# A change to a kernel

A Trainium2 kernel in Tile. Each change is traced through the code before it is run; then its result is given, and at the end why.

## The inputs

From the reference program:

~~~python
D_MODEL = 1024
BATCH = 1
SEQ = 256
DEPTH = 2
DIFF_QK_DIM = 64
DIFF_V_DIM = 2 * DIFF_QK_DIM
N_DIFF_HEADS = (D_MODEL // 2) // DIFF_V_DIM
DIFF_WIDTH = N_DIFF_HEADS * DIFF_V_DIM
SG_GROUP_DIM = 128
N_SG_GROUPS = (D_MODEL // 2) // SG_GROUP_DIM
SG_WIDTH = N_SG_GROUPS * SG_GROUP_DIM
MIX_WIDTH = DIFF_WIDTH + SG_WIDTH
CHUNK = 128
QK_COLS = N_DIFF_HEADS * 2 * DIFF_QK_DIM
IN_COLS = 2 * QK_COLS + DIFF_WIDTH + 2 * SG_WIDTH
ROPE_THETA = 10000.0
Q_BLOCK = 128
N_EXPERT_GROUPS = 4
EXPERTS_PER_GROUP = 8
N_EXPERTS = N_EXPERT_GROUPS * EXPERTS_PER_GROUP
TOP_K_IN_GROUP = 2
D_EXPERT = 512
DEEPNORM_ALPHA = (2.0 * DEPTH) ** 0.25
DEEPNORM_BETA = (8.0 * DEPTH) ** -0.25
LN_EPS = 1e-5
ADA_SCALE = 0.1
kernel_name = "hymba_diffattn_sgmlp_hmoe_deepnorm"
~~~

The reference program's inputs, by name, type and shape:

~~~text
x: float32 [1, 256, 1024]
c: float32 [1, 1024]
w_ada: float32 [2, 1024, 6144]
b_ada: float32 [2, 6144]
w_in: float32 [2, 1024, 2560]
lambda_q1: float32 [2, 64]
lambda_k1: float32 [2, 64]
lambda_q2: float32 [2, 64]
lambda_k2: float32 [2, 64]
subln_g: float32 [2, 128]
sg_ln_g: float32 [2, 4, 128]
sg_ln_b: float32 [2, 4, 128]
w_spatial: float32 [2, 4, 128, 128]
b_spatial: float32 [2, 4, 128]
w_out: float32 [2, 1024, 1024]
ln1_g: float32 [2, 1024]
ln1_b: float32 [2, 1024]
w_group: float32 [2, 1024, 4]
b_group: float32 [2, 4]
w_router: float32 [2, 4, 1024, 8]
b_router: float32 [2, 4, 8]
w_gate: float32 [2, 32, 1024, 512]
w_up: float32 [2, 32, 1024, 512]
w_down: float32 [2, 32, 512, 1024]
ln2_g: float32 [2, 1024]
ln2_b: float32 [2, 1024]
~~~

## The kernel

This version passes the check below. Parts that the changes do not touch are left out, as marked.

~~~python
import math
from contextlib import ExitStack
import concourse.bass as bass
import concourse.tile as tile
from concourse import mybir
from concourse._compat import with_exitstack
F32 = mybir.dt.float32
BF16 = mybir.dt.bfloat16
I32 = mybir.dt.int32
AF = mybir.ActivationFunctionType
ALU = mybir.AluOpType
AX = mybir.AxisListType
PSUM = bass.MemoryType.PSUM
P = 128
SLOTS = 64
RING = 16
EPS = 1e-5
LNEXP = "natural_log_exp_and_others"
OFF = 1024.0
@with_exitstack
def kernel_body(
    ctx: ExitStack,
    tc: tile.TileContext,
    x, c, w_ada, b_ada, w_in, lambda_q1, lambda_k1, lambda_q2, lambda_k2, subln_g,
    sg_ln_g, sg_ln_b, w_spatial, b_spatial, w_out, ln1_g, ln1_b, w_group, b_group,
    w_router, b_router, w_gate, w_up, w_down, ln2_g, ln2_b, rope_cos, rope_sin,
    out,
):
    nc = tc.nc
    V, S, G, T = nc.vector, nc.scalar, nc.gpsimd, nc.tensor
    L = w_in.shape[0]
    D = x.shape[2]
    NT = x.shape[1]
    NTC = NT // P
    KD = D // P
    DE = w_gate.shape[3]
    KF = DE // P
    NE = w_gate.shape[1]
    NG = w_group.shape[2]
    EG = NE // NG
    NQ = NE // 4
    H = 4
    ALPHA = (2.0 * L) ** 0.25
    HALF = D // 2
    ctx.enter_context(tc.manual_schedule())
    ring = ctx.enter_context(tc.tile_pool(name="ring", bufs=RING))
    const = ctx.enter_context(tc.tile_pool(name="const", bufs=1))
    small = ctx.enter_context(tc.tile_pool(name="small", bufs=2))
    rows = ctx.enter_context(tc.tile_pool(name="rows", bufs=2))
    pa = ctx.enter_context(tc.tile_pool(name="pa", bufs=2, space=PSUM))
    py = ctx.enter_context(tc.tile_pool(name="py", bufs=2, space=PSUM))
    pm = ctx.enter_context(tc.tile_pool(name="pm", bufs=2, space=PSUM))
    stream = []
    def add(key, src):
        stream.append((key, src))
    def add_k(keys_srcs):
        for hf in range(2):
            for key, w in keys_srcs:
                add(key + (hf,), w.rearrange("(p k) f -> p k f", k=KD)[:, 4 * hf:4 * hf + 4, :])
    def add_ada(l, qs):
        add_k([(("ada", l, q), w_ada[l][:, q * 512:(q + 1) * 512]) for q in qs])
    def add_in(l, secs):
        for s in secs:
            add_k([(("in", l, s), w_in[l][:, s * 512:(s + 1) * 512])])
    def add_out(l):
        for hf in (1, 0):
            for h in range(2):
                add(("out", l, h, hf), w_out[l][hf * 512:(hf + 1) * 512, h * 512:(h + 1) * 512]
                    .rearrange("(k p) f -> p k f", p=P))
    def add_experts(l):
        for e in range(0, NE, 2):
            for nm, w in (("gate", w_gate), ("up", w_up)):
                add_k([((nm, l, e + j), w[l, e + j]) for j in (0, 1)])
            for h in range(2):
                for j in (0, 1):
                    add(("down", l, e + j, h), w_down[l, e + j][:, h * 512:(h + 1) * 512]
                        .rearrange("(k p) f -> p k f", p=P))
    Q_, K_, V_, U_, VS_ = 0, 1, 2, 3, 4
# ... lines 79 to 93 left out
    held = {}
    done_keys = set()
    pos = {"issued": 0, "done": 0}
    def pump(limit=RING):
        while pos["issued"] < len(stream) and pos["issued"] - pos["done"] < limit:
            key, src = stream[pos["issued"]]
            t = ring.tile([P, 4 * 512], F32, tag="w", name="w_" + "_".join(map(str, key)))
            v = t.rearrange("p (k f) -> p k f", k=4)
            nc.sync.dma_start(v, src)
            held[key] = v
            pos["issued"] += 1
    def done(*keys):
        done_keys.update(keys)
        while pos["done"] < len(stream) and stream[pos["done"]][0] in done_keys:
            held.pop(stream[pos["done"]][0])
            pos["done"] += 1
        pump()
    cT = const.tile([P, KD], F32, name="cT")
    nc.sync.dma_start(cT, c.rearrange("o (p k) -> (o p) k", k=KD))
    X = const.tile([P, NTC, KD, P], F32, name="X")
    hT = const.tile([P, KD, NT], F32, name="hT")
    def Xn(tci, half=None):
        v = X[:, tci] if half is None else X[:, tci, :, half * 64:(half + 1) * 64]
        return v.rearrange("t k p -> t p k")
    badac = const.tile([P, L, 6, KD], F32, name="badac")
    nc.sync.dma_start(badac, b_ada.rearrange("l (s p k) -> p l s k", s=6, k=KD))
    cos = const.tile([P, NTC, 32], F32, name="cos")
    nc.sync.dma_start(cos, rope_cos.rearrange("(c p) f -> p c f", p=P))
    sin = const.tile([P, NTC, 32], F32, name="sin")
# ... lines 123 to 127 left out
    ident = const.tile([P, P], F32, name="ident")
    G.memset(ident, 0.0)
    G.affine_select(ident, ident, pattern=[[-1, P]], base=0, channel_multiplier=1,
                    compare_op=ALU.not_equal, fill=1.0)
    identb = const.tile([P, P], BF16, name="identb")
    V.tensor_copy(identb, ident)
    maskb = const.tile([P, P], BF16, name="maskb")
    G.memset(maskb, 0.0)
    G.affine_select(maskb, maskb, pattern=[[-1, P]], base=0, channel_multiplier=1,
                    compare_op=ALU.is_ge, fill=-3.0e37)
    onesb = const.tile([P, P], BF16, name="onesb")
    G.memset(onesb, 1.0)
    upper = const.tile([P, P], BF16, name="upper")
    G.memset(upper, 1.0)
    G.affine_select(upper, upper, pattern=[[1, P]], base=0, channel_multiplier=-1,
                    compare_op=ALU.is_gt, fill=0.0)
    ones = const.tile([1, P], F32, name="ones")
    G.memset(ones, 1.0)
    iota = const.tile([P, SLOTS], F32, name="iota")
    G.iota(iota, pattern=[[1, SLOTS]], base=-int(OFF), channel_multiplier=0,
           allow_small_or_imprecise_dtypes=True)
    desc = const.tile([P, 8], F32, name="desc")
    G.iota(desc, pattern=[[-1, 8]], base=8, channel_multiplier=0, allow_small_or_imprecise_dtypes=True)
    epsc = const.tile([P, 1], F32, name="epsc")
    G.memset(epsc, EPS)
    dma = G.dma_start
    lncol = const.tile([P, 4, L, KD], F32, name="lncol")
    assert L == 2
    R_LN1G, R_LN1B, R_LN2G, R_LN2B, R_ADA, R_SG, R_BS, NROW = 0, 2, 4, 6, 8, 12, 14, 15
    rw = const.tile([NROW, D], F32, name="rw")
    rws = const.tile([NROW, 1], F32, name="rws")
    G.memset(rws, ALPHA)
    for r in (R_LN2G + L - 1, R_LN2B + L - 1):
        G.affine_select(rws, rws, pattern=[[0, 1]], base=-r, channel_multiplier=1,
                        compare_op=ALU.not_equal, fill=1.0)
    G.affine_select(rws, rws, pattern=[[0, 1]], base=R_ADA - 1, channel_multiplier=-1,
                    compare_op=ALU.is_ge, fill=1.0)
    sublnc = const.tile([P, L], F32, name="sublnc")
    brt = const.tile([NG + NE, L], F32, name="brt")
    selg = const.tile([P, 2], F32, name="selg")
    for i in range(2):
        V.tensor_tensor(selg[:, i:i + 1], ident[:, 64 * i:64 * i + 1], ident[:, 64 * i + 32:64 * i + 33], op=ALU.add)
    wrs = [const.tile([P, KD, NG + NE], F32, name=f"wr{l}") for l in range(L)]
    wTs = [const.tile([P, 4, P], F32, name=f"wT{l}") for l in range(L)]
    lam = const.tile([P, L], F32, name="lam")
    stage = {}
    def lam_init(l):
        return 0.8 - 0.6 * math.exp(-0.3 * l)
    def setup_loads(fp):
        dma(rw[R_LN1G:R_LN1G + L], ln1_g)
        dma(rw[R_LN1B:R_LN1B + L], ln1_b)
        dma(rw[R_LN2G:R_LN2G + L], ln2_g)
        dma(rw[R_LN2B:R_LN2B + L], ln2_b)
        for l in range(L):
            dma(rw[R_ADA + 2 * l:R_ADA + 2 * l + 2], b_ada[l].rearrange("(s d) -> s d", s=6)[2::3])
        dma(rw[R_SG:R_SG + L, 0:512], sg_ln_g.rearrange("l g f -> l (g f)"))
        dma(rw[R_SG:R_SG + L, 512:1024], sg_ln_b.rearrange("l g f -> l (g f)"))
        dma(rw[R_BS:R_BS + 1], b_spatial.rearrange("(o l) g t -> o (l g t)", o=1))
        dma(sublnc, subln_g.rearrange("l (p o) -> p l o", o=1))
        dma(brt[0:NG], b_group.rearrange("l (g o) -> g l o", o=1))
        dma(brt[NG:NG + NE], b_router.rearrange("l g (e o) -> (g e) l o", o=1))
        for i, w in enumerate((ln1_g, ln1_b, ln2_g, ln2_b)):
            dma(lncol[:, i], w.rearrange("l (p k) -> p l k", k=KD))
        lst = fp.tile([1, 2, 512], F32, tag="zv", name="lamst")
        lamv = lst[:, 0, :].rearrange("o (l v f) -> o l v f", l=L, v=4)
        for i, w in enumerate((lambda_q1, lambda_k1, lambda_q2, lambda_k2)):
            dma(lamv[:, :, i, :], w.rearrange("(o l) f -> o l f", o=1))
        stage["lam"] = lst
        for l in range(L):
            wsp = fp.tile([P, 4, P], F32, tag="e", name=f"wsp{l}")
            dma(wsp, w_spatial[l].rearrange("g t s -> t g s"))
            G.affine_select(wsp, wsp, pattern=[[0, 4], [-1, P]], base=0, channel_multiplier=1,
                            compare_op=ALU.is_ge, fill=0.0)
            stage["w", l] = wsp
        for l in range(L):
            st = fp.tile([P, 3 * P], F32, tag="aT", name=f"rst{l}")
            rg = st[:, 0:KD * NG].rearrange("p (k g) -> p k g", g=NG)
            dma(rg, w_group[l].rearrange("(p k) g -> p k g", k=KD))
            G.tensor_copy(wrs[l][:, :, 0:NG], rg)
            rr = st[:, P:P + KD * NE].rearrange("p (g k e) -> p g k e", g=NG, e=EG)
            dma(rr, w_router[l].rearrange("g (p k) e -> p g k e", k=KD))
            G.tensor_copy(wrs[l][:, :, NG:].rearrange("p k (g e) -> p g k e", g=NG), rr)
    def setup_compute():
        for l in range(L):
            wsp = stage.pop(("w", l))
            ps = pm.tile([P, 4, P], F32, tag="m", name=f"wTps{l}")
            for g in range(4):
                T.transpose(ps[:, g, :], wsp[:, g, :], ident)
            V.tensor_copy(wTs[l], ps)
        lst = stage.pop("lam")
        lamv = lst[:, 0, :].rearrange("o (l v f) -> o l v f", l=L, v=4)
        pr = lst[:, 1, 0:L * P].rearrange("o (l v f) -> o l v f", l=L, v=2)
        V.tensor_tensor(pr, lamv[:, :, 0::2, :], lamv[:, :, 1::2, :], op=ALU.mult)
        sm = const.tile([1, L, 2], F32, name="lamsm")
        V.tensor_reduce(sm, pr, axis=AX.X, op=ALU.add)
        ex = const.tile([1, L, 2], F32, name="lamex")
        S.activation(ex, sm, AF.Exp)
        lr = const.tile([1, L], F32, name="lamrow")
        V.tensor_tensor(lr, ex[:, :, 1], ex[:, :, 0], op=ALU.subtract)
        for l in range(L):
            V.tensor_scalar_add(lr[:, l:l + 1], lr[:, l:l + 1], -lam_init(l))
        ps = pm.tile([P, 512], F32, tag="m", name="lamps")
        T.matmul(ps[:, 0:L], ones, lr, start=True, stop=True)
        V.tensor_copy(lam, ps[:, 0:L])
    def spread(ps, r, c0, start, stop):
        T.matmul(ps, ident[0:NROW, r:r + 1].to_broadcast([NROW, P]), rw[:, c0:c0 + 512],
                 start=start, stop=stop)
    csl = const.tile([P, KD], F32, name="csl")
    S.activation(csl, cT, AF.Silu)
    csw = const.tile([P, KD, 32], F32, name="csw")
    V.tensor_copy(csw, csl.unsqueeze(2).to_broadcast([P, KD, 32]))
    S.preload_act_table_set(LNEXP)
    modc = const.tile([P, L, 4, KD], F32, name="modc")
    def ada_add(l, first, raw):
        src = 0 if first == 0 else 3
        V.tensor_tensor(modc[:, l, first:first + 2, :], raw, badac[:, l, src:src + 2, :], op=ALU.add)
    def ada_cols(l, first, base, pool):
        ps = pa.tile([P, 512], F32, tag="a", name=f"ada{l}_{base}")
        for k in range(KD):
            for j in range(4):
                T.matmul(ps[32 * j:32 * j + 32], csw[:, k, :], held["ada", l, base + j, k // 4][:, k % 4, :],
                         start=(k == 0), stop=(k == KD - 1))
            if k % 4 == 3:
                done(*[("ada", l, base + j, k // 4) for j in range(4)])
        r = pool.tile([P, 512], F32, tag="t2", name=f"adar{l}_{first}")
        S.copy(r, ps)
        raw = small.tile([P, 2, KD], F32, tag="adaraw", name=f"adaraw{l}_{first}")
        for k0 in (0, 4):
            tp = pm.tile([64, 4, 2, 2, 32], F32, tag="m", name="adaT")
# ... lines 257 to 262 left out
    def ada_cols_first(l, first, base, pool, x_in):
        raw = small.tile([P, 2, KD], F32, tag="adaraw", name=f"adaraw{l}_{first}")
        for q in range(4):
            ps = pa.tile([P, 512], F32, tag="a", name=f"ada{l}_{base}_{q}")
            for hf in range(2):
                w = held["ada", l, base + q, hf]
                for j in range(4):
                    T.matmul(ps[32 * j:32 * j + 32], csw[:, 4 * hf + j, :], w[:, j, :],
                             start=(hf == 0), stop=(hf == 1))
                done(("ada", l, base + q, hf))
            r = pool.tile([P, 512], F32, tag="t2", name=f"adar{l}_{first}_{q}")
            S.copy(r, ps)
            h = q % 2
            if q == 2:
                x_in()
            for k0 in (0, 4):
                tp = pm.tile([64, 4, 4, 32], F32, tag="m", name="adaT")
                for k in range(4):
                    T.transpose(tp[:, k].rearrange("p j c -> p (j c)"), r[:, k0 + k::KD], ident)
                V.tensor_reduce(raw[64 * h:64 * h + 64, q // 2, k0:k0 + 4], tp[:, :, :, 0], axis=AX.X, op=ALU.add)
        ada_add(l, first, raw)
    def gate_row(l, base, which, pool):
        ps = pa.tile([P, 512], F32, tag="a", name=f"gate{l}_{base}")
        row = ident[0:NROW, R_ADA + 2 * l + which // 3:R_ADA + 2 * l + which // 3 + 1].to_broadcast([NROW, 32])
        for i in range(2):
            T.matmul(ps[64 * i:64 * i + 32], row, rw[:, i * 512:(i + 1) * 512], start=True, stop=False)
        for k in range(0, KD, 2):
            for i in range(2):
                w = held["ada", l, base + i, k // 4]
                for j in range(2):
                    p0 = 64 * i + 32 * j
                    T.matmul(ps[p0:p0 + 32], csw[:, k + j, :], w[:, (k + j) % 4, :],
                             start=(k == 0 and j == 1), stop=(k == KD - 2))
            if k % 4 == 2:
                done(*[("ada", l, base + i, k // 4) for i in range(2)])
        r = pool.tile([P, 512], F32, tag="t2", name=f"gr{l}_{which}")
        S.copy(r, ps)
        full = rows.tile([P, D], F32, tag="row", name=f"gt{l}_{which}")
        for h in range(2):
            ps2 = pm.tile([P, 512], F32, tag="m", name="gtps")
            T.matmul(ps2, selg[:, h:h + 1].to_broadcast([P, P]), r, start=True, stop=True)
            V.tensor_scalar_add(full[:, h * 512:(h + 1) * 512], ps2, 1.0)
        return full
    def rescale_step(h, r, op):
        ps = pm.tile([P, 512], F32, tag="m", name="rsps")
        spread(ps, r, h * 512, True, True)
        for tci in range(NTC):
            V.tensor_tensor(Xn(tci, h), Xn(tci, h), ps.rearrange("t (p k) -> t p k", k=KD), op=op)
    def rescale(rg, rb):
        for h in range(2):
            rescale_step(h, rg, ALU.mult)
            rescale_step(h, rb, ALU.add)
    def affine_cols(l, sub):
        gc = small.tile([P, KD], F32, tag=f"gc{sub}", name=f"gc{l}_{sub}")
        bc = small.tile([P, KD], F32, tag=f"bc{sub}", name=f"bc{l}_{sub}")
        sh, sc = modc[:, l, 2 * sub, :], modc[:, l, 2 * sub + 1, :]
        V.tensor_scalar_add(gc, sc, 1.0)
        if sub == 0 and l == 0:
            V.tensor_copy(bc, sh)
            return gc, bc
        g, b = (lncol[:, 0, l], lncol[:, 1, l]) if sub else (lncol[:, 2, l - 1], lncol[:, 3, l - 1])
        V.tensor_tensor(bc, b, gc, op=ALU.mult)
        V.tensor_tensor(bc, bc, sh, op=ALU.add)
        V.tensor_tensor(gc, gc, g, op=ALU.mult)
        return gc, bc
    def rstd_of(dst, v, scale, shape, nm):
        ve = small.tile(shape, F32, tag="rs_v" + nm, name="rsv")
        V.tensor_scalar(ve, v, scale, EPS, op0=ALU.mult, op1=ALU.add)
        y = small.tile(shape, F32, tag="rs_y" + nm, name="rsy")
        S.activation(y, ve, AF.Ln)
        S.activation(y, y, AF.Exp, scale=-0.5)
        t = small.tile(shape, F32, tag="rs_t" + nm, name="rst")
        if shape[1] == 1:
            V.scalar_tensor_tensor(t, y, ve, y, op0=ALU.mult, op1=ALU.mult)
        else:
            V.tensor_tensor(t, y, y, op=ALU.mult)
            V.tensor_tensor(t, t, ve, op=ALU.mult)
        V.tensor_scalar(t, t, -0.5, 1.5, op0=ALU.mult, op1=ALU.add)
        V.tensor_tensor(dst, y, t, op=ALU.mult)
    def mean_rstd(st):
        mv = small.tile([P, 2], F32, tag="mv", name="mv")
        V.bn_aggr(mv, st)
        rs = small.tile([P, 1], F32, tag="rs", name="rs")
        rstd_of(rs, mv[:, 1:2], 1.0, [P, 1], "ln")
        return mv[:, 0:1], rs
    def normalise(tci):
        st = small.tile([P, 2, 6], F32, tag="bnst", name="bnst")
        flat = X[:, tci].rearrange("t k p -> t (k p)")
        for h in range(2):
            V.bn_stats(st[:, h, :], flat[:, h * 512:(h + 1) * 512])
        mu, rs = mean_rstd(st)
        V.tensor_scalar(flat, flat, mu, rs, op0=ALU.subtract, op1=ALU.mult)
    def normalise_psum(tci, ps):
        st = small.tile([P, 2, 6], F32, tag="bnst", name="bnst")
        for h in range(2):
            V.bn_stats(st[:, h, :], ps[:, h, :])
        mu, rs = mean_rstd(st)
        nm = small.tile([P, 1], F32, tag="nm", name="nm")
        V.scalar_tensor_tensor(nm, mu, -1.0, rs, op0=ALU.mult, op1=ALU.mult)
        S.activation(Xn(tci, 1), ps[:, 1, :].rearrange("t (p k) -> t p k", k=KD), AF.Identity, scale=rs, bias=nm)
        V.tensor_scalar(Xn(tci, 0), ps[:, 0, :].rearrange("t (p k) -> t p k", k=KD), mu, rs,
                        op0=ALU.subtract, op1=ALU.mult)
    def make_hT(gc, bc, tci):
        for kk in range(0, KD, 4):
            ps = pm.tile([P, 4, P], F32, tag="m", name="hTps")
            for k in range(4):
                T.transpose(ps[:, k, :], X[:, tci, kk + k, :], ident)
            for i in range(4):
                k = kk + i
                dst = hT[:, k, tci * P:(tci + 1) * P]
                if i % 2 == 0:
                    V.tensor_scalar(dst, ps[:, i, :], gc[:, k:k + 1], bc[:, k:k + 1], op0=ALU.mult, op1=ALU.add)
                else:
                    S.activation(dst, ps[:, i, :], AF.Identity, scale=gc[:, k:k + 1], bias=bc[:, k:k + 1])
    def section(l, s, tci):
        ps = pa.tile([P, 512], F32, tag="a", name=f"sec{l}_{s}_{tci}")
        for k in range(KD):
            T.matmul(ps, hT[:, k, tci * P:(tci + 1) * P], held["in", l, s, k // 4][:, k % 4, :],
                     start=(k == 0), stop=(k == KD - 1))
            if tci == NTC - 1 and k % 4 == 3:
                done(("in", l, s, k // 4))
        return ps
    def mixing(l, fp, y_prev):
        gc, bc = affine_cols(l, 0)
        if l > 0:
            gt1 = gate_row(l, 4, 2, fp)
        for tci in range(NTC):
            if l > 0:
                normalise_psum(tci, y_prev[tci])
            make_hT(gc, bc, tci)
            if tci == 0:
                q0 = section(l, Q_, 0)
        if l == 0:
            for tci in range(NTC):
                G.tensor_scalar_mul(X[:, tci], X[:, tci], ALPHA)
        qk = fp.tile([P, 2, H, NT], F32, tag="qk", name="qk")
        wT = wTs[l]
        rq = {}
        def rope(ps, which, tci):
            pv = ps.rearrange("t (m h f) -> t m h f", h=2, f=32)
            a = fp.tile([P, 8, 2, 32], F32, tag="t2", name="ropea")
            b = fp.tile([P, 8, 2, 32], F32, tag="t2", name="ropeb")
            cb = cos[:, tci, :].unsqueeze(1).to_broadcast([P, 16, 32])
            sb = sin[:, tci, :].unsqueeze(1).to_broadcast([P, 8, 32])
            V.tensor_tensor(a.rearrange("t m h f -> t (m h) f"), ps.rearrange("t (m f) -> t m f", f=32), cb,
                            op=ALU.mult)
            V.tensor_tensor(b[:, :, 0, :], pv[:, :, 1, :], sb, op=ALU.mult)
            V.tensor_tensor(b[:, :, 1, :], pv[:, :, 0, :], sb, op=ALU.mult)
            V.tensor_tensor(a[:, :, 0, :], a[:, :, 0, :], b[:, :, 0, :], op=ALU.subtract)
            V.tensor_tensor(a[:, :, 1, :], a[:, :, 1, :], b[:, :, 1, :], op=ALU.add)
            rq[which, tci] = a.rearrange("t m h f -> t (m h f)")
        def qk_T(which, tci):
            a = rq.pop((which, tci))
            ps = pm.tile([P, H, P], F32, tag="m", name="qkTps")
            for h in range(H):
                T.transpose(ps[:, h, :], a[:, h * P:(h + 1) * P], ident)
            S.copy(qk[:, which, :, tci * P:(tci + 1) * P], ps)
        zv = fp.tile([P, NTC, 512], F32, tag="zv", name="zv")
        def vs_part(tci):
            ps = section(l, VS_, tci)
            S.activation(zv[:, tci, :], ps, AF.Gelu)
        def vs_norm():
            mv = small.tile([P, NTC, 4, 2], F32, tag="sgmv", name="sgmv")
            for tci in range(NTC):
                for g in range(4):
                    st = small.tile([P, 6], F32, tag="sgst", name="sgst")
                    V.bn_stats(st, zv[:, tci, g * P:(g + 1) * P])
                    V.bn_aggr(mv[:, tci, g, :], st)
            rs = small.tile([P, NTC, 4], F32, tag="sgrs", name="sgrs")
            rstd_of(rs.rearrange("p c g -> p (c g)"), mv[:, :, :, 1].rearrange("p c g -> p (c g)"), 1.0,
                    [P, NTC * 4], "sg")
            for tci in range(NTC):
                for g in range(4):
                    z = zv[:, tci, g * P:(g + 1) * P]
                    V.tensor_scalar(z, z, mv[:, tci, g, 0:1], rs[:, tci, g:g + 1], op0=ALU.subtract, op1=ALU.mult)
            for c0, op in ((0, ALU.mult), (512, ALU.add)):
                ps = pm.tile([P, 512], F32, tag="m", name="sgps")
                spread(ps, R_SG + l, c0, True, True)
                for tci in range(NTC):
                    V.tensor_tensor(zv[:, tci, :], zv[:, tci, :], ps, op=op)
        kcols = [(0, P), (P, 3 * P)]
        es = {}
        def scores(h):
            s_ps = py.tile([P, 2, 512], F32, tag="s", name=f"s{h}")
            for qc in range(2):
                c0, c1 = kcols[qc]
                for m in range(2):
                    T.matmul(s_ps[:, m, c0:c1], qk[64 * m:64 * m + 64, 0, h, qc * P:(qc + 1) * P],
                             qk[64 * m:64 * m + 64, 1, h, 0:(qc + 1) * P], start=True, stop=True)
                for m in range(2):
                    T.matmul(s_ps[:, m, c1 - P:c1], identb, maskb, start=False, stop=True,
                             skip_group_check=True)
            mx = small.tile([P, 2, 2], F32, tag="mx", name="mx")
            e = fp.tile([P, 2, 3 * P], F32, tag="e", name=f"e{h}")
            sm = small.tile([P, 2, 2], F32, tag="smx", name="smx")
            for qc in range(2):
                c0, c1 = kcols[qc]
                V.tensor_reduce(mx[:, qc, :], s_ps[:, :, c0:c1], axis=AX.X, op=ALU.max)
            V.tensor_scalar_mul(mx, mx, -0.125)
            for qc in range(2):
                c0, c1 = kcols[qc]
                for m in range(2):
                    S.activation(e[:, m, c0:c1], s_ps[:, m, c0:c1], AF.Exp, scale=0.125,
                                 bias=mx[:, qc, m:m + 1], accum_out=sm[:, qc, m:m + 1])
            V.reciprocal(sm, sm)
            V.tensor_scalar_mul(sm[:, :, 1], sm[:, :, 1], lam[:, l:l + 1])
            for qc in range(2):
                c0, c1 = kcols[qc]
                V.tensor_scalar_mul(e[:, 0, c0:c1], e[:, 0, c0:c1], sm[:, qc, 0:1])
                V.scalar_tensor_tensor(e[:, 0, c0:c1], e[:, 1, c0:c1], sm[:, qc, 1:2], e[:, 0, c0:c1],
                                       op0=ALU.mult, op1=ALU.add)
            es[h] = e
        aTs = {}
        def a_T(h):
            e = es.pop(h)
            ps = pm.tile([P, 3, P], F32, tag="m", name="aTps")
            for i in range(3):
                T.transpose(ps[:, i, :], e[:, 0, i * P:(i + 1) * P], ident)
            t = fp.tile([P, 3, P], F32, tag="aT", name=f"aT{h}")
            V.tensor_copy(t, ps)
            aTs[h] = t
        def att(qc, vv):
            o_ps = pa.tile([P, 512], F32, tag="a", name=f"att{qc}")
            ov = o_ps.rearrange("t (h d) -> t h d", h=H)
            for h in range(H):
                vh = slice(h * P, (h + 1) * P)
                if qc == 0:
                    T.matmul(ov[:, h, :], aTs[h][:, 0, :], vv[:, 0, vh], start=True, stop=True)
                else:
                    T.matmul(ov[:, h, :], aTs[h][:, 1, :], vv[:, 0, vh], start=True, stop=False)
                    T.matmul(ov[:, h, :], aTs[h][:, 2, :], vv[:, 1, vh], start=False, stop=True)
            return ov
        def att_norm(ov, qc):
            ss = small.tile([P, H], F32, tag="attss", name="attss")
            at = fp.tile([P, H, P], F32, tag="t2", name=f"at{qc}")
            for h in range(H):
                S.activation(at[:, h, :], ov[:, h, :], AF.Square, accum_out=ss[:, h:h + 1])
            rs = small.tile([P, H], F32, tag="attrs", name="attrs")
            rstd_of(rs, ss, 1.0 / P, [P, H], "at")
            V.tensor_tensor(at, ov, rs.unsqueeze(2).to_broadcast([P, H, P]), op=ALU.mult)
            return at
        def att_T(qc, at):
            ps = pm.tile([P, H, P], F32, tag="m", name="attT")
            for h in range(H):
                T.transpose(ps[:, h, :], at[:, h, :], ident)
            V.tensor_scalar(cat[:, :, qc * P:(qc + 1) * P], ps, sublnc[:, l:l + 1], 1.0 - lam_init(l),
                            op0=ALU.mult, op1=ALU.mult)
        def spatial():
            ps = py.tile([P, 2, 512], F32, tag="s", name="mix")
            for n in range(NTC):
                spread(ps[:, n, :], R_BS, l * 512, True, True)
                for g in range(4):
                    T.matmul(ps[:, n, g * P:(g + 1) * P], zv[:, n, g * P:(g + 1) * P], wT[:, g, :],
                             start=False, stop=True, skip_group_check=True)
                zn = zu[:, :, n * P:(n + 1) * P]
                V.tensor_tensor(zn, zn, ps[:, n, :].rearrange("c (g t) -> c g t", g=4), op=ALU.mult)
        zu = fp.tile([P, 4, NT], F32, tag="zu", name="zu")
        def u_part(g):
            ps = pa.tile([P, 512], F32, tag="a", name=f"u{g}")
            for k in range(KD):
                T.matmul(ps[:, 0:NT], held["in", l, U_, k // 4][:, k % 4, g * P:(g + 1) * P], hT[:, k, :],
                         start=(k == 0), stop=(k == KD - 1))
                if g == 3 and k % 4 == 3:
                    done(("in", l, U_, k // 4))
            S.activation(zu[:, g, :], ps[:, 0:NT], AF.Gelu)
        q1 = section(l, Q_, 1)
        rope(q0, 0, 0)
        qk_T(0, 0)
        rope(q1, 0, 1)
        if l == 0:
            V.tensor_scalar_mul(rw, rw, rws)
            gt1 = gate_row(l, 4, 2, fp)
        k0 = section(l, K_, 0)
        qk_T(0, 1)
        rope(k0, 1, 0)
        if l == 0:
            setup_compute()
        k1 = section(l, K_, 1)
        qk_T(1, 0)
        rope(k1, 1, 1)
        vs_part(0)
        qk_T(1, 1)
        vs_part(1)
        S.preload_act_table_set(LNEXP)
        u_part(0)
        vs_norm()
        u_part(1)
        u_part(2)
        u_part(3)
        S.preload_act_table_set(LNEXP)
        spatial()
        scores(0)
        scores(1)
        vv = fp.tile([P, NTC, 512], F32, tag="zv", name="vv")
        S.copy(vv[:, 0, :], section(l, V_, 0))
        a_T(0)
        scores(2)
        if l > 0:
            rescale_step(0, R_LN2G + l - 1, ALU.mult)
            rescale_step(0, R_LN2B + l - 1, ALU.add)
        a_T(1)
        scores(3)
        S.copy(vv[:, 1, :], section(l, V_, 1))
        if l + 1 < L:
            ada_cols(l + 1, 0, 0, fp)
        a_T(2)
        if l > 0:
            rescale_step(1, R_LN2G + l - 1, ALU.mult)
            rescale_step(1, R_LN2B + l - 1, ALU.add)
        a_T(3)
        cat = fp.tile([P, H, NT], F32, tag="qk", name="cat")
        ovs = [att(qc, vv) for qc in range(2)]
        o_ps = [py.tile([P, 2, 512], F32, tag="s", name=f"wo{tci}") for tci in range(NTC)]
        def wo(tci, h, hf):
            w = held["out", l, h, hf]
            for kk in range(4):
                T.matmul(o_ps[tci][:, h, :], (cat, zu)[hf][:, kk, tci * P:(tci + 1) * P], w[:, kk, :],
                         start=(hf == 1 and kk == 0), stop=(hf == 0 and kk == 3))
            if tci == NTC - 1:
                done(("out", l, h, hf))
# ... lines 583 to 587 left out
        for tci in range(NTC):
            for h in range(2):
                wo(tci, h, 0)
                residual(tci, h, o_ps[tci][:, h, :], gt1, fp)
            normalise(tci)
    def residual(tci, h, ps, gt, pool):
        t = pool.tile([P, 512], F32, tag="t2", name="res")
        V.tensor_tensor(t, ps, gt[:, h * 512:(h + 1) * 512], op=ALU.mult)
        xv = Xn(tci, h)
        V.tensor_tensor(xv, xv, t.rearrange("t (p k) -> t p k", k=KD), op=ALU.add)
    def one_hot_max(lg, n, nm):
        shape = [P, NTC, n]
        m = small.tile([P, NTC, 1], F32, tag="ohm" + nm, name="ohm" + nm)
        V.tensor_reduce(m, lg, axis=AX.X, op=ALU.max)
        oh = small.tile(shape, F32, tag="oh" + nm, name="oh" + nm)
        V.tensor_tensor(oh, lg, m.to_broadcast(shape), op=ALU.is_equal)
        V.tensor_tensor(oh, oh, desc[:, 0:n].unsqueeze(1).to_broadcast(shape), op=ALU.mult)
        f = small.tile([P, NTC, 1], F32, tag="ohf" + nm, name="ohf" + nm)
        V.tensor_reduce(f, oh, axis=AX.X, op=ALU.max)
        V.tensor_tensor(oh, oh, f.to_broadcast(shape), op=ALU.is_equal)
        return m, oh
    def routing(l, wr, fp):
        ada_cols(l, 2, 6, fp)
        gc, bc = affine_cols(l, 1)
        for tci in range(NTC):
            make_hT(gc, bc, tci)
        NL = NG + NE
        ps = pa.tile([P, 512], F32, tag="a", name="rt")
        for k in range(KD):
            T.matmul(ps[0:NL, 0:NT], wr[:, k, :], hT[:, k, :], start=(k == 0), stop=(k == KD - 1))
        lgT = fp.tile([NL, NT], F32, tag="zu", name="lgT")
        V.tensor_scalar_add(lgT, ps[0:NL, 0:NT], brt[:, l:l + 1])
        ps2 = pa.tile([P, 512], F32, tag="a", name="rt2")
        for tci in range(NTC):
            T.transpose(ps2[:, tci * NL:(tci + 1) * NL], lgT[:, tci * P:(tci + 1) * P], ident[0:NL, 0:NL])
        lg = small.tile([P, NTC, NL], F32, tag="lg", name="lg", bufs=1)
        V.tensor_copy(lg.rearrange("p c n -> p (c n)"), ps2[:, 0:NTC * NL])
        gt2 = gate_row(l, 10, 5, fp)
        gl = lg[:, :, 0:NG]
        gm, goh = one_hot_max(gl, NG, "g")
        ge = small.tile([P, NTC, NG], F32, tag="ge", name="ge")
        V.tensor_tensor(ge, gl, gm.to_broadcast([P, NTC, NG]), op=ALU.subtract)
        S.activation(ge, ge, AF.Exp)
        gp = small.tile([P, NTC, 1], F32, tag="gp", name="gp")
        V.tensor_reduce(gp, ge, axis=AX.X, op=ALU.add)
        V.reciprocal(gp, gp)
        sh4 = [P, NTC, NG, EG]
        big = small.tile(sh4, F32, tag="big", name="big", bufs=1)
        for tci in range(NTC):
            V.tensor_tensor(big[:, tci], lg[:, tci, NG:].rearrange("p (g e) -> p g e", g=NG),
                            goh[:, tci, :].unsqueeze(2).to_broadcast([P, NG, EG]), op=ALU.mult)
        sel = small.tile([P, NTC, EG], F32, tag="sel", name="sel")
        V.tensor_reduce(sel, big.rearrange("p c g e -> p c e g"), axis=AX.X, op=ALU.add)
        m1, o1 = one_hot_max(sel, EG, "a")
        V.scalar_tensor_tensor(sel, o1, -3.0e38, sel, op0=ALU.mult, op1=ALU.add)
        m2, o2 = one_hot_max(sel, EG, "b")
        d = small.tile([P, NTC, 1], F32, tag="dd", name="dd")
        V.tensor_tensor(d, m2, m1, op=ALU.subtract)
        S.activation(d, d, AF.Exp)
        w1 = small.tile([P, NTC, 1], F32, tag="w1", name="w1")
        V.tensor_scalar_add(w1, d, 1.0)
        V.reciprocal(w1, w1)
        V.tensor_tensor(w1, w1, gp, op=ALU.mult)
        w2 = small.tile([P, NTC, 1], F32, tag="w2", name="w2")
        V.tensor_tensor(w2, w1, d, op=ALU.mult)
        both = small.tile([P, NTC, EG], F32, tag="both", name="both")
        V.tensor_tensor(both, o1, o2, op=ALU.add)
        V.tensor_tensor(o1, o1, w1.to_broadcast([P, NTC, EG]), op=ALU.mult)
        V.tensor_tensor(o2, o2, w2.to_broadcast([P, NTC, EG]), op=ALU.mult)
        V.tensor_tensor(o1, o1, o2, op=ALU.add)
        comb = small.tile(sh4, F32, tag="comb", name="comb")
        mk = small.tile(sh4, BF16, tag="mk", name="mk")
        for tci in range(NTC):
            gb_ = goh[:, tci, :].unsqueeze(2).to_broadcast([P, NG, EG])
            V.tensor_tensor(mk[:, tci], gb_, both[:, tci, :].unsqueeze(1).to_broadcast([P, NG, EG]), op=ALU.mult)
            V.tensor_tensor(comb[:, tci], gb_, o1[:, tci, :].unsqueeze(1).to_broadcast([P, NG, EG]), op=ALU.mult)
        mkf = mk.rearrange("p c g e -> p c (g e)")
        ps3 = pa.tile([P, 512], F32, tag="a", name="rt3")
        pos_ps = ps3[:, 0:NTC * NE].rearrange("p (c e) -> p c e", e=NE)
        T.matmul(pos_ps[:, 0, :], upper, mkf[:, 0, :], start=True, stop=True)
        T.matmul(pos_ps[:, 1, :], upper, mkf[:, 1, :], start=True, stop=False)
        T.matmul(pos_ps[:, 1, :], onesb, mkf[:, 0, :], start=False, stop=True)
        cnt_ps = ps3[:, 128:128 + NE]
        T.matmul(cnt_ps, onesb, mkf[:, 0, :], start=True, stop=False)
        T.matmul(cnt_ps, onesb, mkf[:, 1, :], start=False, stop=True)
        posm = small.tile([P, NTC, NE], F32, tag="posm", name="posm")
        V.scalar_tensor_tensor(posm, mkf, -OFF, pos_ps, op0=ALU.mult, op1=ALU.add)
        ovc = small.tile([P, NTC, NE], F32, tag="ovc", name="ovc")
        V.tensor_scalar(ovc, pos_ps, float(SLOTS), None, op0=ALU.is_ge)
        V.tensor_tensor(ovc, ovc, comb.rearrange("p c g e -> p c (g e)"), op=ALU.mult)
        cm = small.tile([P, 1], F32, tag="cm", name="cm")
        V.tensor_reduce(cm, cnt_ps, axis=AX.X, op=ALU.max)
        ci = small.tile([P, 1], I32, tag="ci", name="ci")
        V.tensor_copy(ci, cm)
        return gc, bc, comb.rearrange("p c g e -> p c (g e)"), posm, ovc, ci, gt2
    def experts(l, gc, bc, comb, posm, gt2, mp):
        Gs, Ws, XTs = {}, {}, {}
        def selection(q):
            g = mp.tile([P, NTC, 4 * SLOTS], F32, tag="G", name=f"G{q}")
            for tci in range(NTC):
                sh = [P, 4, SLOTS]
                V.tensor_tensor(g[:, tci, :].rearrange("p (e s) -> p e s", s=SLOTS), iota.unsqueeze(1).to_broadcast(sh),
                                posm[:, tci, 4 * q:4 * q + 4].unsqueeze(2).to_broadcast(sh), op=ALU.is_equal)
            Gs[q] = g
        def weights(q):
            w = mp.tile([P, NTC, 4 * SLOTS], F32, tag="W", name=f"W{q}")
            for tci in range(NTC):
                sh = [P, 4, SLOTS]
                V.tensor_tensor(w[:, tci, :].rearrange("p (e s) -> p e s", s=SLOTS),
                                Gs[q][:, tci, :].rearrange("p (e s) -> p e s", s=SLOTS),
                                comb[:, tci, 4 * q:4 * q + 4].unsqueeze(2).to_broadcast(sh), op=ALU.mult)
            Ws[q] = w
        def gather(q):
            g = Gs[q]
            for j in range(2):
                XTs[2 * q + j] = mp.tile([P, KD, P], F32, tag="XT", name=f"XT{2 * q + j}", bufs=3)
            for kk in range(0, KD, 2):
                ps = pm.tile([P, 2, 2, P], F32, tag="m", name="gps")
# ... lines 706 to 709 left out
                for k in (kk, kk + 1):
                    for j in range(2):
                        dst = XTs[2 * q + j][:, k, :]
                        if j == 0:
                            V.tensor_scalar(dst, ps[:, k - kk, j, :], gc[:, k:k + 1], bc[:, k:k + 1],
                                            op0=ALU.mult, op1=ALU.add)
                        else:
                            S.activation(dst, ps[:, k - kk, j, :], AF.Identity,
                                         scale=gc[:, k:k + 1], bias=bc[:, k:k + 1])
        y = [py.tile([P, 2, 512], F32, tag="s", name=f"y{tci}") for tci in range(NTC)]
        wts, eos = {}, {}
        def proj(i, nm):
            xt = XTs[i]
            ps = pa.tile([P, 512], F32, tag="a", name=f"{nm}{i}")
            for k in range(KD):
                for j in range(2):
                    T.matmul(ps[64 * j:64 * j + 64], xt[:, k, 64 * j:64 * j + 64],
                             held[nm, l, 2 * i + j, k // 4][:, k % 4, :], start=(k == 0), stop=(k == KD - 1))
                if k % 4 == 3:
                    done(*[(nm, l, 2 * i + j, k // 4) for j in range(2)])
            return ps
        def scatter(i):
            wt, eo = wts.pop(i), eos.pop(i)
            for tci in range(NTC):
                for h in range(2):
                    T.matmul(y[tci][:, h, :], wt[:, tci, :], eo[:, h, :],
                             start=(i == 0), stop=(i == NE // 2 - 1))
        def add_x():
            for tci in range(NTC):
                for h in range(2):
                    T.matmul(y[tci][:, h, :], ident, Xn(tci, h), start=False, stop=False)
        def w_T(i):
            w = Ws[i // 2]
            ps = pm.tile([P, NTC, P], F32, tag="m", name="wtps")
            for tci in range(NTC):
                T.transpose(ps[:, tci, :], w[:, tci, (i % 2) * P:(i % 2 + 1) * P], ident)
            t = mp.tile([P, NTC, P], F32, tag="wt", name=f"wt{i}", bufs=1)
            S.copy(t, ps)
            wts[i] = t
# ... lines 749 to 751 left out
        for i in range(NE // 2):
            gps = proj(i, "gate")
            sg = mp.tile([P, 512], F32, tag="sg", name=f"sg{i}", bufs=1)
            S.activation(sg, gps, AF.Silu)
            ups = proj(i, "up")
            XTs.pop(i)
            a = mp.tile([P, 512], F32, tag="a", name=f"act{i}", bufs=1)
            V.tensor_tensor(a, sg, ups, op=ALU.mult)
# ... lines 760 to 768 left out
            ps = pm.tile([P, KF, P], F32, tag="m", name="atps")
            for kk in range(KF):
                T.transpose(ps[:, kk, :], a[:, kk * P:(kk + 1) * P], ident)
            aT = mp.tile([P, KF, P], F32, tag="aT", name=f"eaT{i}", bufs=1)
            V.tensor_copy(aT, ps)
            eo = mp.tile([P, 2, 512], F32, tag="eo", name=f"eo{i}", bufs=1)
            for h in range(2):
                ps = pm.tile([P, 512], F32, tag="m", name="dps")
                for kk in range(KF):
                    for j in range(2):
                        T.matmul(ps[64 * j:64 * j + 64], aT[:, kk, 64 * j:64 * j + 64],
                                 held["down", l, 2 * i + j, h][:, kk, :],
                                 start=(kk == 0), stop=(kk == KF - 1))
                V.tensor_tensor(eo[:, h, :], ps, gt2[:, h * 512:(h + 1) * 512], op=ALU.mult)
                done(*[("down", l, 2 * i + j, h) for j in range(2)])
            eos[i] = eo
            if i == NE // 2 - 3:
                rescale(R_LN1G + l, R_LN1B + l)
                if l + 1 == L:
                    for nm, r in (("g", R_LN2G), ("b", R_LN2B)):
                        if nm == "g":
                            fin[nm] = rows.tile([P, D], F32, tag="row", name="fing")
                        else:
                            fin[nm] = mp.tile([P, D], F32, tag="fin", name="finb", bufs=1)
                        for h in range(2):
                            ps = pm.tile([P, 512], F32, tag="m", name="finps")
# ... lines 795 to 799 left out
        scatter(NE // 2 - 1)
        return y
    def spill(l, ovc, ci, gt, y, mp):
        n = nc.values_load(ci[0:1, 0:1], min_val=0, max_val=NT)
        with tc.If(n > SLOTS):
# ... lines 805 to 807 left out
            with tc.For_i(0, NE, 1) as e:
                for kk in range(KF):
                    f0 = kk * P
                    wg = mp.tile([P, KD, P], F32, tag="XT", name="ovg", bufs=3)
                    G.dma_start(wg, w_gate[l][bass.ds(e, 1), :, f0:f0 + P].rearrange(
                        "o (p k) f -> p (o k) f", k=KD))
                    wu = mp.tile([P, KD, P], F32, tag="XT", name="ovu", bufs=3)
                    G.dma_start(wu, w_up[l][bass.ds(e, 1), :, f0:f0 + P].rearrange(
                        "o (p k) f -> p (o k) f", k=KD))
                    wd = mp.tile([P, D], F32, tag="eo", name="ovd", bufs=1)
                    G.dma_start(wd, w_down[l][bass.ds(e, 1), f0:f0 + P, :].rearrange("o p f -> p (o f)"))
                    gps = pa.tile([P, 512], F32, tag="a", name="ovgp")
                    ups = pa.tile([P, 512], F32, tag="a", name="ovup")
# ... lines 821 to 823 left out
                    aT = mp.tile([P, NT], F32, tag="sg", name="ova", bufs=1)
                    S.activation(aT, gps[:, 0:NT], AF.Silu)
                    V.tensor_tensor(aT, aT, ups[:, 0:NT], op=ALU.mult)
                    for tci in range(NTC):
                        for h in range(2):
                            T.matmul(y[tci][:, h, :], aT[:, tci * P:(tci + 1) * P], wd[:, h * 512:(h + 1) * 512],
                                     start=(kk == 0), stop=(kk == KF - 1))
                for tci in range(NTC):
                    for h in range(2):
                        t = mp.tile([P, 512], F32, tag="t2", name="ovt")
                        V.tensor_scalar_mul(t, y[tci][:, h, :], ovc[:, tci, bass.ds(e, 1)])
                        V.tensor_tensor(t, t, gt[:, h * 512:(h + 1) * 512], op=ALU.mult)
                        xv = Xn(tci, h)
                        V.tensor_tensor(xv, xv, t.rearrange("t (p k) -> t p k", k=KD), op=ALU.add)
            for tci in range(NTC):
                for h in range(2):
# ... lines 840 to 842 left out
    for l in range(L):
        with tc.tile_pool(name=f"front{l}", bufs=2) as fp0:
            class FP:
                bufs = {"t2": 3, "qk": 1, "zv": 1, "e": 2, "aT": 4, "zu": 1}
                def tile(self, shape, dt, tag, name, bufs=None):
                    return fp0.tile(shape, dt, tag=tag, name=name + f"_{l}", bufs=bufs or self.bufs[tag])
            fp = FP()
            if l == 0:
                setup_loads(fp)
                def x_in():
                  for tci in range(NTC):
                    xn = hT.rearrange("p k t -> p (k t)")[:, tci * D:(tci + 1) * D]
                    (V.tensor_copy if tci else S.copy)(X[:, tci], xn.rearrange("t (p k) -> t k p", k=KD))
                ada_cols_first(0, 0, 0, fp, x_in)
            mixing(l, fp, y)
            gc, bc, comb, posm, ovc, ci, gt2 = routing(l, wrs[l], fp)
        with tc.tile_pool(name=f"moe{l}", bufs=2) as mp0:
            class MP:
                bufs = {"t2": 1, "G": 1, "W": 1}
                def tile(self, shape, dt, tag, name, bufs=None):
                    return mp0.tile(shape, dt, tag=tag, name=name + f"_{l}", bufs=bufs or self.bufs[tag])
            mp = MP()
            y = experts(l, gc, bc, comb, posm, gt2, mp)
            spill(l, ovc, ci, gt2, y, mp)
            S.preload_act_table_set(LNEXP)
            if l + 1 == L:
                for tci in range(NTC):
                    st = small.tile([P, 2, 6], F32, tag="bnst", name="bnst")
# ... lines 871 to 873 left out
                    for h in range(2):
                        o = mp.tile([P, 512], F32, tag=("sg", "a")[h], name=f"o{tci}{h}", bufs=1)
                        c0 = slice(h * 512, (h + 1) * 512)
                        V.scalar_tensor_tensor(o, y[tci][:, h, :], mu, fin["g"][:, c0], op0=ALU.subtract, op1=ALU.mult)
                        V.scalar_tensor_tensor(o, o, rs, fin["b"][:, c0], op0=ALU.mult, op1=ALU.add)
                        (nc.sync if h else S).dma_start(out[0, tci * P:(tci + 1) * P, c0], o)
_INS = ['x', 'c', 'w_ada', 'b_ada', 'w_in', 'lambda_q1', 'lambda_k1', 'lambda_q2', 'lambda_k2', 'subln_g',
        'sg_ln_g', 'sg_ln_b', 'w_spatial', 'b_spatial', 'w_out', 'ln1_g', 'ln1_b', 'w_group', 'b_group',
        'w_router', 'b_router', 'w_gate', 'w_up', 'w_down', 'ln2_g', 'ln2_b']
_OUTS = [((1, 256, 1024), 'float32')]
def _rope_tables(seq, dim):
    import numpy as _np
    inv = 1.0 / (_np.float32(10000.0) ** (_np.arange(0, dim, 2, dtype=_np.float32) / _np.float32(dim)))
    ang = _np.arange(seq, dtype=_np.float32)[:, None] * inv[None, :].astype(_np.float32)
    return _np.cos(ang).astype(_np.float32), _np.sin(ang).astype(_np.float32)
def kernel(**inputs):
    import numpy as _np
# ... lines 891 to 896 left out
    def take(name, a):
        arrays[f"in_{name}_dram"] = a
        args.append(nc.dram_tensor(f"in_{name}_dram", a.shape, _mybir.dt.from_np(a.dtype),
                                   kind="ExternalInput").ap())
# ... lines 901 to 905 left out
    for i, (shape, dtype) in enumerate(_OUTS):
        args.append(nc.dram_tensor(f"out_{i}_dram", shape, _mybir.dt.from_np(_np.dtype(dtype)),
# ... lines 908 to 910 left out
    r = _run(nc, [arrays], core_ids=[0])
    return r.results[0]["out_0_dram"]
~~~

## The check

Each version is built for the chip and then run in the instruction-level simulator with its race detector on. The run must end, and the outputs must be finite and agree with the reference within bounds. A version can fail by a data race, a semaphore race, a deadlock, NaN or inf, wrong values, a read of memory that it has not written, or a refusal by the build. The simulator fills memory that was never written with NaN and refuses most reads of bytes that still belong to an earlier tile. Tile gives a tile its slot at its first write; tiles of one tag take their slots in the order in which the code first writes them, while other ready work may be reordered; a deadlock over slots is found when the kernel is built.

## Change 1, to the kernel above

~~~diff
--- before.py
+++ after.py
@@ -281,7 +281,7 @@
                     T.transpose(tp[:, k].rearrange("p j c -> p (j c)"), r[:, k0 + k::KD], ident)
                 V.tensor_reduce(raw[64 * h:64 * h + 64, q // 2, k0:k0 + 4], tp[:, :, :, 0], axis=AX.X, op=ALU.add)
         ada_add(l, first, raw)
-    def gate_row(l, base, which, pool):
+    def gate_sum(l, base, which):
         ps = pa.tile([P, 512], F32, tag="a", name=f"gate{l}_{base}")
         row = ident[0:NROW, R_ADA + 2 * l + which // 3:R_ADA + 2 * l + which // 3 + 1].to_broadcast([NROW, 32])
         for i in range(2):
@@ -295,6 +295,8 @@
                              start=(k == 0 and j == 1), stop=(k == KD - 2))
             if k % 4 == 2:
                 done(*[("ada", l, base + i, k // 4) for i in range(2)])
+        return ps
+    def gate_finish(l, which, ps, pool):
         r = pool.tile([P, 512], F32, tag="t2", name=f"gr{l}_{which}")
         S.copy(r, ps)
         full = rows.tile([P, D], F32, tag="row", name=f"gt{l}_{which}")
@@ -385,7 +387,7 @@
     def mixing(l, fp, y_prev):
         gc, bc = affine_cols(l, 0)
         if l > 0:
-            gt1 = gate_row(l, 4, 2, fp)
+            gt1 = gate_finish(l, 2, gate_sum(l, 4, 2), fp)
         for tci in range(NTC):
             if l > 0:
                 normalise_psum(tci, y_prev[tci])
@@ -531,12 +533,10 @@
         rope(q1, 0, 1)
         if l == 0:
             V.tensor_scalar_mul(rw, rw, rws)
-            gt1 = gate_row(l, 4, 2, fp)
+            gt1 = gate_finish(l, 2, gate_sum(l, 4, 2), fp)
         k0 = section(l, K_, 0)
         qk_T(0, 1)
         rope(k0, 1, 0)
-        if l == 0:
-            setup_compute()
         k1 = section(l, K_, 1)
         qk_T(1, 0)
         rope(k1, 1, 1)
@@ -550,6 +550,8 @@
         u_part(2)
         u_part(3)
         S.preload_act_table_set(LNEXP)
+        if l == 0:
+            setup_compute()
         spatial()
         scores(0)
         scores(1)
@@ -622,7 +624,7 @@
             T.transpose(ps2[:, tci * NL:(tci + 1) * NL], lgT[:, tci * P:(tci + 1) * P], ident[0:NL, 0:NL])
         lg = small.tile([P, NTC, NL], F32, tag="lg", name="lg", bufs=1)
         V.tensor_copy(lg.rearrange("p c n -> p (c n)"), ps2[:, 0:NTC * NL])
-        gt2 = gate_row(l, 10, 5, fp)
+        gsum = gate_sum(l, 10, 5)
         gl = lg[:, :, 0:NG]
         gm, goh = one_hot_max(gl, NG, "g")
         ge = small.tile([P, NTC, NG], F32, tag="ge", name="ge")
@@ -670,6 +672,7 @@
         cnt_ps = ps3[:, 128:128 + NE]
         T.matmul(cnt_ps, onesb, mkf[:, 0, :], start=True, stop=False)
         T.matmul(cnt_ps, onesb, mkf[:, 1, :], start=False, stop=True)
+        gt2 = gate_finish(l, 5, gsum, fp)
         posm = small.tile([P, NTC, NE], F32, tag="posm", name="posm")
         V.scalar_tensor_tensor(posm, mkf, -OFF, pos_ps, op0=ALU.mult, op1=ALU.add)
         ovc = small.tile([P, NTC, NE], F32, tag="ovc", name="ovc")
~~~

### Trace

1. Diff, in order.
 - `gate_row` is split. `gate_sum` fills one `pa` tile (tag "a") and returns `ps`. `gate_finish` copies it to `r` (tag "t2"), then writes `full` (tag "row") through two `pm` tiles (tag "m").
 - Both `gt1` calls become the nested pair.
 - `setup_compute()` leaves its place between `rope(k0, 1, 0)` and `section(l, K_, 1)`. It goes behind `u_part(3)` and the second `S.preload_act_table_set(LNEXP)`, just before `spatial()`.
 - In `routing`, the gate sum stays in its place, and `gate_finish` goes behind the `cnt_ps` matmuls.

2. Nested `gt1` calls. The statements run in the old order: sum, `S.copy(r, ps)`, then two selections into `full`. The arguments `(l, 2, ps, fp)` match `gate_finish(l, which, ps, pool)`. `base` is no longer needed after the sum, and `which` only serves a name there. Nothing changes.

3. Does the held gate bank starve tag "a" (2 slots) in `routing`? The first writes go rt, rt2, gate, rt3, behind the tile of `ada_cols`.
 - rt's last reader is the `V.tensor_scalar_add` into `lgT`, so gate can take its slot.
 - rt2's last reader is the copy into `lg`, issued before the one-hot work, so rt3 takes that slot while gate stays live.
 - No further "a" tile is requested before `gate_finish`, whose `S.copy(r, ps)` frees gate.
 - rt3 is still read by `posm`, `ovc` and `cm` afterwards, and `gate_finish` asks only for "m" banks.
 Two live tiles fit in two slots.

4. Ring and rows around that split. The `done(...)` calls stay inside `gate_sum`, so ring progress is as before. `gt2` is still the next "row" tile after `gt1`, and it is first used in `experts`. The gate and rt3 accumulation groups lie in different banks, so one group's start flag clears no bits of the other (the Trainium skill, PSUM page: `first_mm` clears only the bank holding its output). This hunk is sound.

5. Consumers of the moved block. `wTs` is read first in `spatial()`, and `lam` in `scores(0)`. Both follow the new call, so each value has its producer ahead of it. `S.activation(ex, sm, AF.Exp)` now follows the LNEXP preload, so its table set is the intended one. Values alone raise no fault.

6. Staging tiles for the moved block. `wsp0` and `wsp1` fill both slots of tag "e" (`"e": 2`). The next "e" tile is written in `scores(0)`, behind the transposes that read them. The `rst` tiles of tag "aT" are read only in `setup_loads`. Neither tag is blocked.

7. The lambda staging tile is `lst = fp.tile([1, 2, 512], F32, tag="zv", name="lamst")`, and `FP.bufs` gives `"zv": 1`. The four DMAs into `lamv` are its first writes, so it owns the single slot from `setup_loads` on. Its last accessors are in `setup_compute`: `V.tensor_tensor(pr, lamv[:, :, 0::2, :], ...)`, which also writes `lst[:, 1]`, and `V.tensor_reduce(sm, pr, ...)`. Does another "zv" tile come between?
 - `zv = fp.tile([P, NTC, 512], F32, tag="zv", name="zv")` does. Its first write is `S.activation(zv[:, tci, :], ps, AF.Gelu)` in `vs_part(0)`.
 - Before the change, `setup_compute()` preceded `vs_part(0)`, so the slot was free by then.
 - Now the order for l = 0 is `vs_part(0)`, `vs_part(1)`, `u_part(0)`, `vs_norm()`, `u_part(1..3)`, then `setup_compute()`.

8. Following the waits. The zv write on ScalarE needs the release of lamst, and that release depends on the two VectorE instructions of step 7. Ahead of those, VectorE holds `V.bn_stats(st, zv[:, tci, g * P:(g + 1) * P])` of `vs_norm`, which needs the zv write. In code order the cycle is: Gelu write, then lamst release, then `pr`/`sm` on VectorE, then `bn_stats` ahead of them, then the Gelu write again. VectorE is a strict FIFO (the Trainium skill, TensorE page), so `pr` cannot pass a waiting `bn_stats`.

9. Could the two lambda instructions be hoisted when the kernel is built? They depend only on the DMAs. However, the body enters `tc.manual_schedule()`, which points to the written order per engine. The build would then stop at the zv slot with its release still behind. Parts of `vs_norm` are left out, but its printed `bn_stats` and `tensor_scalar` lines already read zv. One slot leaves no second place for zv.

10. Could stale data appear first instead? The slot is handed over only after a release that depends on every accessor, so zv does not overwrite lamst, and the `pr` read never meets foreign bytes. The conflict shows as a wait, not as a bad read.

11. Weighing. The routing split closes by the two-slot count of step 3. The moved `setup_compute()` leaves lamst in the only "zv" slot while zv's first write and its readers come earlier in the code. That cycle does not depend on timing under the written order. The forecast is a deadlock over the "zv" slot in layer 0, found at build. The remaining doubt is whether the builder would reorder the two lambda instructions ahead of `vs_norm`.

Verdict before the run: it deadlocks (chance of passing: 4 in 100).

### Result

The version deadlocked.

~~~text
DeadlockException: Deadlock detected!
Tile zv_0_380 (needed by I-509, InstActivation from kernel.py::425) is waiting for a slot of tag 'zv' of pool 'front0' (bufs=1); all of that tag's slots are held by lamst_0_195.
Tile u0_531 (needed by I-532, InstMatmult from kernel.py::525) is waiting for a slot of tag 'a' of pool 'pa' (bufs=2); all of that tag's slots are held by sec0_4_0_500, sec0_4_1_516.
Tile w_ada_0_6_0_618 (needed by I-619, InstDMACopy from kernel.py::102) is waiting for a slot of tag 'w' of pool 'ring' (bufs=16); all of that tag's slots are held by w_ada_1_0_0_305, w_ada_1_0_1_427, w_ada_1_1_0_311, w_ada_1_1_1_429, w_ada_1_2_0_387, w_ada_1_2_1_439, w_ada_1_3_0_393, w_ada_1_3_1_441, w_in_0_2_0_276, w_in_0_2_1_282, w_in_0_3_0_249, w_in_0_3_1_255, w_out_0_0_0_521, w_out_0_0_1_479, w_out_0_1_0_527, w_out_0_1_1_485.
If the tiles on a line above must be live at the same time, raise bufs= for their tag or give some of them another tag.
  line 912, in kernel: with _tile.TileContext(nc) as tc:
~~~

## Trying a fix

Step 7 found it: `zv_0_380` at I-509 waits for the only "zv" slot, held by `lamst_0_195`. The staging tile needs a slot past `u_part(3)`. The "row" tag has two of equal size, and only `gt1` is written meanwhile, so no space is added.

~~~diff
--- before.py
+++ after.py
@@ -189,5 +189,5 @@
         for i, w in enumerate((ln1_g, ln1_b, ln2_g, ln2_b)):
             dma(lncol[:, i], w.rearrange("l (p k) -> p l k", k=KD))
-        lst = fp.tile([1, 2, 512], F32, tag="zv", name="lamst")
+        lst = rows.tile([1, 2, 512], F32, tag="row", name="lamst")
         lamv = lst[:, 0, :].rearrange("o (l v f) -> o l v f", l=L, v=4)
         for i, w in enumerate((lambda_q1, lambda_k1, lambda_q2, lambda_k2)):
~~~

`zv` finds its slot free, so the Gelu write starts and the "a" and ring waits behind it clear. In "row", `lamst` and layer 0's `gt1` fill both slots; `gt2` comes after `setup_compute()` and takes the slot of `lamst`. Both shapes need 4 KiB per partition, so the pool does not grow. The remaining risk is a second fault behind the deadlock, or a "row" tile in left-out lines; both look unlikely. Chance of passing: 91 in 100.

The patched version passed the check.

The run confirms that `lamst` in a "row" slot removes the wait; the patched version was not run on a chip. The patch cures the fault, and `setup_compute()` keeps its new place. It gives up a free "row" slot until that call. That no "row" tile in left-out lines gets in the way was a guess, which the pass supports. `"zv": 2` should also remove this wait, if 4 KiB more per partition fits; no run tested it.

## Why change 1 failed

The message shows a tile that waits while all slots of its tag are held; a slot is freed only after the last access to its tile. Before the change, `setup_compute()` preceded `vs_part(0)`, so the lambda staging was read out before `zv` was first written.

On a chip. The build stops while the instructions are being ordered, so no program exists and nothing reaches a chip.

The trace in hindsight. The forecast was right. Steps 7 and 8 decided it, and they hold. One sentence of step 9 is false: it says that parts of `vs_norm` are left out, but the function is printed whole; the verdict does not depend on this. Step 9 also rested on a guess, "which points to the written order per engine", since what `tc.manual_schedule()` does is not printed. The result settles that doubt, because the lambda work did not free the slot. Step 3's count for `routing`, two live "a" tiles in two slots, holds, and the patched version keeps that split. The trace did not follow the knock-on waits on "a" and on the ring, which the message lists.

To carry over. When a block that reads staged data is moved later, list the tag and `bufs` of each staging tile it reads. Count the tiles of that tag that are first written between the block's old and new place. If they and the staging tiles need more slots than `bufs` at once, a first write must wait; it is a deadlock when the accesses that free the slot stand behind that write, by a data dependency or in an engine's order. With one slot, one such tile is enough to raise the question.
